# A change to a kernel

A Trainium2 kernel in raw Bass. Each change is traced through the code before it is run; then its result is given, and at the end why.

## The inputs

From the reference program:

~~~python
D_MODEL = 2048
BATCH = 1
SEQ = 256
DEPTH = 2
N_A_LAYERS = max(DEPTH // 2, 1)
N_B_LAYERS = DEPTH - N_A_LAYERS
SSM_EXPAND = 2
D_INNER = SSM_EXPAND * D_MODEL
SSM_HEAD_DIM = 64
SSM_HEADS = D_INNER // SSM_HEAD_DIM
SSM_GROUPS = 8
D_STATE = 128
D_CONV = 4
CHUNK = 128
GN = SSM_GROUPS * D_STATE
CONV_DIM = D_INNER + 2 * GN
D_IN_PROJ = D_INNER + CONV_DIM + SSM_HEADS
ATT_HEAD_DIM = 64
ATT_HEADS = D_MODEL // ATT_HEAD_DIM
KV_HEADS = 4
Q_PER_KV = ATT_HEADS // KV_HEADS
Q_WIDTH = ATT_HEADS * ATT_HEAD_DIM
KV_WIDTH = KV_HEADS * ATT_HEAD_DIM
WINDOW = 128
ROT_DIM = ATT_HEAD_DIM // 4
ROPE_THETA = 500000.0
ALPHA = (2.0 * DEPTH) ** 0.25
BETA = (8.0 * DEPTH) ** -0.25
EPS = 1e-5
DEPTH_2 = 1
N_MIXERS = 2
GRID_W = 64
NA_HEADS = 16
NA_HEAD_DIM = D_MODEL // NA_HEADS
WIN_H = 8
WIN_W = 16
ML_PROJ_FACTOR = 2
ML_INNER = ML_PROJ_FACTOR * D_MODEL
ML_HEADS = 4
ML_HEAD_DIM = ML_INNER // ML_HEADS
ML_QKV_BLOCK = 4
ML_CONV_K = 4
ML_CHUNK = 64
MLP_HIDDEN = 4 * D_MODEL
def setup_inputs(seed=0):
    out = dict(first_inputs(seed))
    for name, value in second_inputs(seed + 1).items():
        if name != "x":
            out[name + "_2"] = value
    return out
def setup_inputs(seed=0):
    import zlib
    import numpy as np
    out = dict(_drawn_inputs(seed))
    spreads = {}
    factors = {'a_conv_b': 5.252,
     'a_norm_w': 7.383,
     'kv_b': 8.0,
     'b_q_bias': 8.0,
     'b_sinks': 8.0,
     'norm_mix_2': 7.775,
     'norm_mlp_2': 9.415,
     'na_q_gain_2': 8.0,
     'na_k_gain_2': 8.0,
     'na_rel_bias_2': 2.903}
    for name, (base, spread) in spreads.items():
        noise = np.random.default_rng([zlib.crc32(name.encode()), seed]).standard_normal(out[name].shape)
        drawn = base * np.exp(spread * noise) if base else spread * noise
        out[name] = __import__('jax').numpy.asarray(drawn.astype(out[name].dtype))
    for name, factor in factors.items():
        out[name] = (out[name] * factor).astype(out[name].dtype)
    return out
~~~

## The kernel

This version passes the check below. Parts that the changes do not touch are left out, as marked.

~~~python
from contextlib import ExitStack
import numpy as np
import concourse.bass as bass
from concourse import mybir
P = 128
D = 2048
T = 256
NT = T // P
KT = D // P
ND = D // 512
D_INNER = 4096
NH_S = 64
NG = 8
HG = NH_S // NG
CONV_DIM = 6144
DT_COL = D_INNER + CONV_DIM
X_COL = D_INNER
B_COL = 2 * D_INNER
C_COL = 2 * D_INNER + NG * P
KVH = 4
QPK = 8
NAH = 16
GRID_W = 64
WIN_H = 8
WIN_W = 16
HID = 8192
QT = 4
ALPHA = float(np.float32(4.0 ** 0.25))
EPS = 1e-5
RMS_EPS = 1e-6
NEG = -1e30
NA_SCALE = float(np.float32(P ** -0.5))
QUANT = 12288.0
ALU = mybir.AluOpType
ACT = mybir.ActivationFunctionType
AX_X = mybir.AxisListType.X
# ... lines 37 to 40 left out
C_NORMW = 96
C_CONV = C_NORMW + 32
C_DTB = C_CONV + 48 * 5
C_ALOG = C_DTB + 1
C_QG = C_ALOG + 1
C_KG = C_QG + 1
C_SINK = C_KG + 1
C_DSK = C_SINK + 32
NCOL = C_DSK + NH_S
K_ID, K_TRI, K_ATT, K_FREQ = 0, 128, 512, 896
NCON = 904
def plan():
    u = []
    def b(tag, w, col):
        return [("B", tag + (i,), w, 4 * i, col) for i in range(4)]
    def out_proj(g):
        return [("B", ("ao", g, nb), "a_w_out", 4 * g, nb * 512) for nb in range(ND)]
# ... lines 58 to 87 left out
def pieces12(x, n):
    out = []
    for _ in range(n):
        step = 2.0 ** (np.floor(np.log2(abs(x))) - 11)
        p = float(np.round(x / step) * step)
        out.append(p)
        x -= p
    return out
class Lines:
    def __init__(self, nc, ctx):
        self.nc, self.ctx = nc, ctx
        self.q = {e: [] for e in ("sync", "act", "dve", "pe", "pool")}
        self.n = {}
    def sem(self, name):
        s = self.ctx.enter_context(self.nc.semaphore(name))
        self.n[name] = 0
        return (name, s)
    def put(self, eng, fn, after, sem=None, by=1):
        waits = {}
        for w in after:
            for name, s, v in (w if isinstance(w, list) else [w]):
                if v > waits.get(name, (s, 0))[1]:
                    waits[name] = (s, v)
        self.q[eng].append((fn, waits, sem, by))
        if sem is None:
            return []
        self.n[sem[0]] += by
        return [(sem[0], sem[1], self.n[sem[0]])]
    def run(self, eng, e):
        seen = {}
        for fn, waits, sem, by in self.q[eng]:
            for name, (s, v) in waits.items():
                if seen.get(name, 0) < v:
                    e.wait_ge(s, v)
                    seen[name] = v
            r = fn(e)
            if sem is not None:
                r.then_inc(sem[1], by)
def stack_kernel(nc, wst, xT, xtok, pos, cols, rows, nabias, consts, out, dbg=None, upto=None):
# ... lines 127 to 129 left out
    NU = len(units)
    scratch = nc.dram_tensor("cum_scratch", [NH_S, T], F32, kind="Internal").ap()
    with ExitStack() as ctx:
        L = Lines(nc, ctx)
        def sb(name, shape, dt=F32):
            return ctx.enter_context(nc.sbuf_tensor(name, shape, dt))
        s_raw = [L.sem(f"s_raw{i}") for i in range(3)]
        s_hi, s_lo, s_mm = L.sem("s_hi"), L.sem("s_lo"), L.sem("s_mm")
        s_act, s_dve, s_pe, s_pool = L.sem("s_act"), L.sem("s_dve"), L.sem("s_pe"), L.sem("s_pool")
# ... lines 139 to 142 left out
        A1h = sb("A1h", [P, KT, T], F32R)
        A1l = sb("A1l", [P, KT, T], F32R)
        A2h = sb("A2h", [P, KT, T], F32R)
        A2l = sb("A2l", [P, KT, T], F32R)
        XR = sb("XR", [P, NT, D])
        CO = sb("CO", [P, NCOL])
        KO = sb("KO", [P, NCON])
        SM = sb("SM", [P, 512])
        W = sb("W", [P, 11904])
        bank = [ctx.enter_context(nc.psum_tensor(f"bank{i}", [P, 512], F32)) for i in range(8)]
        def A(fn, *after):
            return L.put("act", fn, after, s_act)
        def V(fn, *after):
            return L.put("dve", fn, after, s_dve)
        def G(fn, *after):
            return L.put("pool", fn, after, s_pool)
        def M(fn, *after, sig=False):
            return L.put("pe", fn, after, s_pe if sig else None)
        def load_dma(dst, src, sem, *after):
            return L.put("sync", lambda e: e.dma_start(dst, src), after, sem, 16)
        def dma(dst, src, name, *after):
            return load_dma(dst, src, L.sem(name), *after)
        def act(out_, in_, func, *after, **kw):
            return A(lambda e: e.activation(out_, in_, func, **kw), *after)
        def tt(out_, a, b, op, *after):
            return V(lambda e: e.tensor_tensor(out_, a, b, op), *after)
        def ts(out_, a, s1, s2, op0, op1, *after):
            if s2 is None:
                return V(lambda e: e.tensor_scalar(out_, a, s1, None, op0), *after)
            return V(lambda e: e.tensor_scalar(out_, a, s1, s2, op0, op1), *after)
        def stt(out_, a, s, b, op0, op1, *after):
            return V(lambda e: e.scalar_tensor_tensor(out=out_, in0=a, scalar=s, in1=b, op0=op0, op1=op1), *after)
        def ttr(out_, a, b, scale, init, op0, op1, acc, *after):
            return V(lambda e: e.tensor_tensor_reduce(out=out_, in0=a, in1=b, scale=scale, scalar=init,
                                                      op0=op0, op1=op1, accum_out=acc), *after)
        def vcopy(out_, in_, *after):
            return V(lambda e: e.tensor_copy(out_, in_), *after)
        def transpose(out_, in_, *after, sig=False, n=P):
            return M(lambda e: e.transpose(out_, in_, KO[0:n, K_ID:K_ID + n]), *after, sig=sig)
        def mm(out_, lhsT, rhs, start, stop, *after, sig=False):
            return M(lambda e: e.matmul(out_, lhsT, rhs, start=start, stop=stop), *after, sig=sig)
        def rsqrt(dst, src, n, *after):
            return G(lambda e: e.tensor_tensor(dst, src, SM[:, S_MH:S_MH + n], ALU.pow), *after)
        S_MH = 0
        S_COS = 8
        S_SIN = 40
        S_BN = 72
        S_MV = 120
        S_RS = 124
        S_NB = 126
        S_R2 = 128
        S_SS = 130
        S_A = 132
        S_G2N, S_B2N = 160, 176
        S_T = 192
        N_SUM2 = 248 + 4
        main_free = [[], [], [], []]
        side = [bank[4 + i] for i in range(4)]
        side_free = [[] for _ in range(4)]
        nxt_bank = [0]
        nxt_side = [0]
        def side_bank():
            nxt_side[0] += 1
            return nxt_side[0] % 4
        def main_bank():
            b = nxt_bank[0] % 4
            nxt_bank[0] += 1
            return b
        k = V(lambda e: e.memset(W[:, 4096:4096 + 384], 0.0))
        for _ in range(5):
            mm(side[3][:, 0:T], W[:, 4096:4096 + P], W[:, 4096 + P:4096 + P + T], True, True, k)
        raw_tok, hi_tok, lo_tok, mm_tok, w_tok = {}, {}, {}, {}, {}
        def load(u):
            if u < NU:
                raw_tok[u] = load_dma(raw[:, u % 3, :], wst[u], s_raw[u % 3],
                                      *([hi_tok[u - 3], lo_tok[u - 3]] if u >= 3 else []))
        def hi(u):
            if u < NU and u not in hi_tok:
                s = u % 3
                hi_tok[u] = L.put("act", lambda e: e.activation(whi[:, s, :], raw[:, s, :], ACT.Copy),
                                  [raw_tok[u], mm_tok[u - 3]], s_hi)
        def lo(u):
            if u < NU and u not in lo_tok:
                s = u % 3
                lo_tok[u] = L.put("dve", lambda e: e.tensor_tensor(wlo[:, s, :], raw[:, s, :], whi[:, s, :],
                                                                   ALU.subtract),
                                  [raw_tok[u], hi_tok[u], mm_tok[u - 3]], s_lo)
                w_tok[u] = [hi_tok[u] + lo_tok[u]] * 4
        t_mh = V(lambda e: e.memset(SM[:, S_MH:S_MH + 8], -0.5))
        a1_tok = [[[], []] for _ in range(KT)]
        a2_tok = [[[], []] for _ in range(KT)]
        s_x0 = [L.sem(f"s_x0_{k}") for k in range(4)]
        s_w = [[L.sem(f"s_w{u}_{k}") for k in range(4)] for u in range(4)]
        xs_tok, w_piece = [], {}
        def load_piece(u, k):
            w_piece[u, k] = load_dma(raw[:, u % 3, k * 512:(k + 1) * 512], wst[u][:, k * 512:(k + 1) * 512], s_w[u][k],
                                     *([hi_tok[u - 3], lo_tok[u - 3]] if u >= 3 else []))
        def split_piece(u, k, high=True, low=True):
            w_in, wh, wl = (b[:, u % 3, k * 512:(k + 1) * 512] for b in (raw, whi, wlo))
            if high:
                hi_tok[u] = L.put("act", lambda e: e.activation(wh, w_in, ACT.Copy), [w_piece[u, k], mm_tok[u - 3]],
                                  s_hi)
            if low:
                lo_tok[u] = L.put("dve", lambda e: e.tensor_tensor(wl, w_in, wh, ALU.subtract),
                                  [w_piece[u, k], hi_tok[u], mm_tok[u - 3]], s_lo)
                w_tok.setdefault(u, []).append(hi_tok[u] + lo_tok[u])
        def load_x(c):
            xc_tok[c] = dma(W[:, c * 1024:(c + 1) * 1024], xT[:, c * 1024:(c + 1) * 1024], f"s_ld_x{c}")
        def stage_x(c):
            xs = W[:, c * 1024:(c + 1) * 1024]
            h = A1h[:, 4 * c:4 * c + 4, :].rearrange("p k t -> p (k t)")
            low = A1l[:, 4 * c:4 * c + 4, :].rearrange("p k t -> p (k t)")
            th = act(h, xs, ACT.Copy, xc_tok[c])
            tl = tt(low, xs, h, ALU.subtract, xc_tok[c], th)
            for k in range(4 * c, 4 * c + 4):
                a1_tok[k] = [th + tl] * 2
            x_staged.extend(th + tl)
        mm_tok[-1] = mm_tok[-2] = mm_tok[-3] = []
        xc_tok, x_staged = {}, []
        for k in range(4):
            xs_tok.append(load_dma(W[:, k * T:(k + 1) * T], xT[:, k * T:(k + 1) * T], s_x0[k]))
            load_piece(0, k)
        for c in (1, 2):
# ... lines 266 to 269 left out
        for k in range(4):
            x_in = W[:, k * T:(k + 1) * T]
            th = act(A1h[:, k, :], x_in, ACT.Copy, xs_tok[k])
            split_piece(0, k, low=False)
            tl = tt(A1l[:, k, :], x_in, A1h[:, k, :], ALU.subtract, xs_tok[k], th)
            split_piece(0, k, high=False)
            a1_tok[k] = [th + tl] * 2
        for k in range(4):
            load_piece(3, k)
# ... lines 279 to 289 left out
        def load_residual():
            for t in range(NT):
                tk = dma(XR[:, t, :], xtok[:, t, :], f"s_ld_xr{t}")
                for nb in range(ND):
                    xr_tok[t][nb] = tk
        def signalled(fn, after=()):
            return L.put("pe", fn, after, s_mm)
        def a_unit(u, b, ah, al, toks):
            s = u % 3
            o = bank[b][:, 0:T]
            for k in range(KT):
                wh, wl = whi[:, s, k * P:(k + 1) * P], wlo[:, s, k * P:(k + 1) * P]
                w = [w_tok[u][k // 4]] + toks[k] + ([main_free[b]] if k == 0 else [])
                mm(o, wh, ah[:, k, :], k == 0, False, *w)
                mm(o, wh, al[:, k, :], False, False)
                if k < KT - 1:
                    mm(o, wl, ah[:, k, :], False, False)
                else:
                    mm_tok[u] = signalled(lambda e: e.matmul(o, wl, ah[:, k, :], start=False, stop=True))
            return [mm_tok[u]]
        def b_half(u, t, b, ah, al, kt0, toks, first, last, ks=range(4)):
            s = u % 3
            o = bank[b][:, :]
            for k in ks:
                h, low = ah[:, kt0 + k, t * P:(t + 1) * P], al[:, kt0 + k, t * P:(t + 1) * P]
                wh, wl = whi[:, s, k * 512:(k + 1) * 512], wlo[:, s, k * 512:(k + 1) * 512]
                w = [w_tok[u][k], toks[kt0 + k][t]]
                if k == 0 and first:
                    w.append(main_free[b])
                mm(o, h, wh, first and k == 0, False, *w)
                mm(o, low, wh, False, False)
                if k < 3:
                    mm(o, h, wl, False, False)
                else:
                    done = signalled(lambda e, o=o, h=h, wl=wl: e.matmul(o, h, wl, start=False, stop=last))
                    if t == 1:
                        mm_tok[u] = done
                    return done
        def add_to_residual(nb, t, b, done, scale=1.0, factor=None):
            x = XR[:, t, nb * 512:(nb + 1) * 512]
            if factor is not None:
                k = stt(x, bank[b][:, :], factor[:, t:t + 1], x, ALU.mult, ALU.add, done, xr_tok[t][nb], r3_tok[0])
            elif scale == 1.0:
                k = tt(x, bank[b][:, :], x, ALU.add, done, xr_tok[t][nb])
            else:
                k = stt(x, x, scale, bank[b][:, :], ALU.mult, ALU.add, done, xr_tok[t][nb])
            main_free[b] = k
            xr_tok[t][nb] = k
        bn_tok = [[None] * ND for _ in range(NT)]
        def bn_piece(nb, t):
            bn_tok[t][nb] = V(lambda e: e.bn_stats(out=SM[:, S_BN + t * 24 + nb * 6:S_BN + t * 24 + nb * 6 + 6],
                                                   in_=XR[:, t, nb * 512:(nb + 1) * 512]), xr_tok[t][nb])
        ss_tok = [[None] * ND for _ in range(NT)]
        def square_piece(nb, t, junk, *after):
            ss_tok[t][nb] = act(junk, XR[:, t, nb * 512:(nb + 1) * 512], ACT.Square, xr_tok[t][nb], *after,
                                accum_out=SM[:, S_A + 4 * t + nb:S_A + 4 * t + nb + 1])
        def rms_rstd(t, dst, eps):
            k = V(lambda e: e.tensor_reduce(SM[:, S_SS + t:S_SS + t + 1], SM[:, S_A + 4 * t:S_A + 4 * t + 4],
                                            axis=AX_X, op=ALU.add), *ss_tok[t])
            k = ts(SM[:, S_SS + t:S_SS + t + 1], SM[:, S_SS + t:S_SS + t + 1], 1.0 / D, eps, ALU.mult, ALU.add, k)
            return rsqrt(SM[:, dst + t:dst + t + 1], SM[:, S_SS + t:S_SS + t + 1], 1, k, t_mh)
        tr_tok = [None] * ND
        class Turner:
            def __init__(self, norm, src, g, b, wtmp, *after):
                self.norm_piece, self.src, self.g, self.b, self.after = norm, src, g, b, after
                self.tmp = [W[:, wtmp + i * 512:wtmp + (i + 1) * 512] for i in range(2)]
                self.free = [[], []]
                self.n_tok = {}
            def norm(self, n):
                if n < 2 * ND:
                    self.n_tok[n] = self.norm_piece(n // 2, n % 2)
            def turn(self, n):
                c, t = n // 2, n % 2
                tmp = self.tmp[t]
                self.e = []
                for pr in range(2):
                    b = (2 * n + pr) % 4
                    for i in range(2):
                        f = (2 * pr + i) * P
                        pt = transpose(side[b][:, i * P:(i + 1) * P], self.src(t, c)[:, f:f + P], self.n_tok[n],
                                       side_free[b], t_ko, sig=True)
                    for i in range(2):
                        k = 4 * c + 2 * pr + i
                        o, x = tmp[:, (2 * pr + i) * P:(2 * pr + i + 1) * P], side[b][:, i * P:(i + 1) * P]
                        e = self.affine(o, x, k, pr == 1, pt, self.free[t])
                    side_free[b] = e
                    self.e += e
                tr_tok[c] = pt
            def affine(self, o, x, k, on_act, *after):
                g, b = self.g[:, k:k + 1], self.b[:, k:k + 1] if self.b is not None else None
                if on_act:
                    return act(o, x, ACT.Identity, *after, *self.after, scale=g, bias=0.0 if b is None else b)
                if b is None:
                    return ts(o, x, g, None, ALU.mult, ALU.bypass, *after, *self.after)
                return ts(o, x, g, b, ALU.mult, ALU.add, *after, *self.after)
            def halve(self, n):
                c, t = n // 2, n % 2
                tmp = self.tmp[t].rearrange("p (k c) -> p k c", k=4)
                h, low = A1h[:, 4 * c:4 * c + 4, t * P:(t + 1) * P], A1l[:, 4 * c:4 * c + 4, t * P:(t + 1) * P]
                th = act(h, tmp, ACT.Copy, self.e)
                tl = tt(low, tmp, h, ALU.subtract, th, self.e)
                self.free[t] = tl
                for k in range(4 * c, 4 * c + 4):
                    a1_tok[k][t] = th + tl
            def norms(self, c):
                for t in range(NT):
                    self.norm(2 * c + t)
            def quarter(self, c):
                if c >= ND:
                    return
                for pr in range(2):
                    n = 2 * c + pr
                    bk = side[n % 4]
                    for i in range(2):
                        for t in range(NT):
                            pt = transpose(bk[:, i * T + t * P:i * T + (t + 1) * P],
                                           self.src(t, c)[:, (2 * pr + i) * P:(2 * pr + i + 1) * P],
                                           self.n_tok[2 * c + t], side_free[n % 4], sig=True)
                    for i in range(2):
                        k = 4 * c + 2 * pr + i
                        e = self.affine(self.tmp[pr][:, i * T:(i + 1) * T], bk[:, i * T:(i + 1) * T], k,
                                        pr == 1 or c == 1, pt, self.free[pr])
                    side_free[n % 4] = e
                    k = 4 * c + 2 * pr
                    tmp = self.tmp[pr].rearrange("p (k c) -> p k c", k=2)
                    th = act(A1h[:, k:k + 2, :], tmp, ACT.Copy, e)
                    tl = tt(A1l[:, k:k + 2, :], tmp, A1h[:, k:k + 2, :], ALU.subtract, th, e)
                    self.free[pr] = tl
                    a1_tok[k] = a1_tok[k + 1] = [th + tl] * 2
                tr_tok[c] = pt
        def ln_stats(t):
            k = V(lambda e: e.bn_aggr(out=SM[:, S_MV + 2 * t:S_MV + 2 * t + 2],
                                      in_=SM[:, S_BN + 24 * t:S_BN + 24 * t + 24]), *bn_tok[t])
            k = ts(SM[:, S_RS + t:S_RS + t + 1], SM[:, S_MV + 2 * t + 1:S_MV + 2 * t + 2], EPS, None,
                   ALU.add, ALU.bypass, k)
            stat_tok[t] = rsqrt(SM[:, S_RS + t:S_RS + t + 1], SM[:, S_RS + t:S_RS + t + 1], 1, k, t_mh)
        def ln_chunk(c, t):
            x = XR[:, t, c * 512:(c + 1) * 512]
            if t == 1 or c == 0:
                k = ts(x, x, SM[:, S_MV + 2 * t:S_MV + 2 * t + 1], SM[:, S_RS + t:S_RS + t + 1],
                       ALU.subtract, ALU.mult, stat_tok[t], xr_tok[t][c])
            else:
                if c == 1:
                    mean_tok[0] = stt(SM[:, S_NB + t:S_NB + t + 1], SM[:, S_MV + 2 * t:S_MV + 2 * t + 1], -1.0,
                                      SM[:, S_RS + t:S_RS + t + 1], ALU.mult, ALU.mult, stat_tok[t])
                k = act(x, x, ACT.Identity, stat_tok[t], mean_tok[0], xr_tok[t][c],
                        scale=SM[:, S_RS + t:S_RS + t + 1], bias=SM[:, S_NB + t:S_NB + t + 1])
            xr_tok[t][c] = k
            return k
        stat_tok = [None, None]
        mean_tok = [None]
        def layernorm(g, b, wtmp, *after):
            return Turner(ln_chunk, lambda t, c: XR[:, t, c * 512:(c + 1) * 512], g, b, wtmp, *after)
        def affine_residual(layer, wrow, wjunk, *after):
            srow = [L.sem(f"s_row{layer}_{i}") for i in range(2)]
            junk_free = []
            ld = {}
            def rowload(c, *free):
                i = c % 2
                for n in range(2):
                    r = 2 * layer + n
                    ld[c] = load_dma(W[:, wrow + i * 1024 + n * 512:wrow + i * 1024 + (n + 1) * 512],
                                     rows[r:r + 1, c * 512:(c + 1) * 512].partition_broadcast(P), srow[i], *free)
            rowload(0, *after)
            rowload(1, *after)
            yield
            for c in range(ND):
                i = c % 2
                g_r = W[:, wrow + i * 1024:wrow + i * 1024 + 512]
                b_r = W[:, wrow + i * 1024 + 512:wrow + i * 1024 + 1024]
                last = []
                for t in range(NT):
                    x = XR[:, t, c * 512:(c + 1) * 512]
                    m = tt(x, x, g_r, ALU.mult, ld[c], xr_tok[t][c], tr_tok[c])
                    m = tt(x, b_r, x, ALU.add, m)
                    xr_tok[t][c] = m
# ... lines 466 to 477 left out
        W_CUM, W_E = 0, 2048
        W_XDT, W_XD, W_ZS, W_Y = 5120, 6144, 7168, 8192
        W_CBM, W_XF = 9216, 9600
        W_DTS = 11136
# ... lines 482 to 493 left out
            def late(banks, done):
                ps = bank[banks[0]]
                k = act(xf[slot], ps[:, 0:T], ACT.Identity, done[0], xf_free[slot], t_co, x_staged,
                        scale=CO[:, c0 + 3:c0 + 4], bias=CO[:, c0 + 4:c0 + 5])
                for j in (1, 2, 3):
                    k = stt(xf[slot][:, j:], ps[:, 0:T - j], CO[:, c0 + 3 - j:c0 + 4 - j], xf[slot][:, j:],
                            ALU.mult, ALU.add, k, done[0])
                main_free[banks[0]] = k
                def post():
                    xf_tok[slot] = act(xf[slot], xf[slot], ACT.Silu, k)
                return post
            return late
        def dt_stage(banks, done):
# ... lines 507 to 533 left out
            k1 = ts(dh, dl, QUANT, None, ALU.add, ALU.bypass, k)
            k1 = ts(dh, dh, QUANT, None, ALU.subtract, ALU.bypass, k1)
            k = tt(dl, dl, dh, ALU.subtract, k, k1)
            k1 = V(lambda e: e.tensor_tensor_scan(ch, dh, dh, 0.0, ALU.add, ALU.bypass), k1)
            k2 = V(lambda e: e.tensor_tensor_scan(cl, dl, dl, 0.0, ALU.add, ALU.bypass), k)
            cum_dram.append(dma(scratch, ch, "s_cumst", k1))
            yield
            k3 = act(u, cl, ACT.Exp, k2, scale=-1.0)
# ... lines 542 to 544 left out
            yield
            for i, (src, kk) in enumerate(((dt, k3), (a, k4), (ch, k1))):
                for t in range(NT):
                    o = side[1][:, (2 * i + t) * n:(2 * i + t + 1) * n]
                    pt = transpose(o, src[:, t * P:(t + 1) * P], kk, t_ko, side_free[1], sig=True, n=n)
            yield
            k = vcopy(W[:, W_DTS:W_DTS + 384], side[1][:, 0:384], pt)
            side_free[1] = k
            dts_tok.append(k)
        def per_head(ap):
            return ap.unsqueeze(2).broadcast_to([P, HG, 64])
        def cum_load(g):
            if g < NG:
                cum_tok[g] = dma(W[:, W_CUM:W_CUM + 2048],
                                 scratch.rearrange("h t -> (h t)").unsqueeze(0)[:, g * 2048:(g + 1) * 2048]
                                 .partition_broadcast(P), f"s_cum{g}", cum_dram[0], cum_free[0], x_staged)
        cum_tok = {}
        cum_free = [[]]
        def ssd(g):
            cum = W[:, W_CUM:W_CUM + 2048]
            E = W[:, W_E:W_E + 3072]
# ... lines 566 to 569 left out
            def differences(heads):
                for h in heads:
                    c = W_DTS + 256 + g * HG + h
                    act(E[:, h * 384:h * 384 + T], cum[:, h * T:(h + 1) * T], ACT.Relu,
                        cum_tok[g], dts_tok[0], m_free[0], scale=-1.0, bias=W[:, c:c + 1])
                    dif[h] = act(E[:, h * 384 + T:(h + 1) * 384], cum[:, h * T + P:(h + 1) * T], ACT.Relu,
                                 scale=-1.0, bias=W[:, c + 64:c + 65])
                    cum_free[0] = dif[h]
            def decays(hh):
                e4 = E[:, hh * 1536:(hh + 1) * 1536]
                return act(e4, e4, ACT.Exp, dif[4 * hh + 3], scale=-1.0)
            def masked(hh, e):
                m = E[:, hh * 1536:(hh + 1) * 1536].rearrange("p (h c) -> p h c", h=4)
                return tt(m, m, mask_t.unsqueeze(1).broadcast_to([P, 4, 384]), ALU.mult, e, kcb)
            def heads_out(hh, m):
                for h in range(4 * hh, 4 * hh + 4):
                    xdt = [W[:, W_XDT + t * 512 + h * 64:W_XDT + t * 512 + (h + 1) * 64] for t in range(NT)]
                    mh = E[:, h * 384:(h + 1) * 384]
                    mm(side[0][:, h * 64:(h + 1) * 64], mh[:, 0:P], xdt[0], True, True,
                       m, xd_tok[0], xd_tok[1], side_free[0], side_free[1])
                    mm(side[1][:, h * 64:(h + 1) * 64], mh[:, P:T], xdt[0], True, False)
                    k = mm(side[1][:, h * 64:(h + 1) * 64], mh[:, T:384], xdt[1], False, True, sig=True)
                return k
            def by_head(ap):
                return ap.rearrange("p (h c) -> p h c", h=HG)
            y = [W[:, W_Y + t * 512:W_Y + (t + 1) * 512] for t in range(NT)]
            for step_n in range(13 + late):
                differences(plan_dif.get(step_n, ()))
                if step_n == (5 if g == 1 else 3):
                    bk = 2
                    mm(side[bk][:, 0:T], xf[0][:, 0:P], xf[1], True, True, xf_tok[0], xf_tok[1], side_free[bk])
                    pt = mm(side[bk][:, T:T + P], xf[0][:, P:T], xf[1][:, P:T], True, True, sig=True)
                    xf_free[0] = xf_free[1] = pt
                    kcb = side_free[bk] = tt(mask_t, side[bk][:, 0:384], tri, ALU.mult, pt, t_ko, cbm_free[0])
# ... lines 604 to 710 left out
        SMR = sb("SMR", [P, 16], F32R)
        rope_tok = []
        rope_last = [[]]
        def rope(x, nh, *after):
            x16 = x[:, :, :, 0:16]
            u = SM[:, 256:256 + 32 * nh].rearrange("p (t h c) -> p t h c", t=NT, h=nh)
            cs = SM[:, S_COS:S_COS + 32].rearrange("p (t o c) -> p t o c", t=NT, o=1).broadcast_to([P, NT, nh, 16])
            sn = SM[:, S_SIN:S_SIN + 32].rearrange("p (t o c) -> p t o c", t=NT, o=1).broadcast_to([P, NT, nh, 16])
            k1 = tt(u[:, :, :, 0:8], x16[:, :, :, 8:16], sn[:, :, :, 0:8], ALU.mult, rope_tok[0], rope_last[0], *after)
            k2 = tt(u[:, :, :, 8:16], x16[:, :, :, 0:8], sn[:, :, :, 8:16], ALU.mult)
            k = tt(x16, x16, cs, ALU.mult, k1, k2)
            rope_last[0] = tt(x16, x16, u, ALU.add, k)
            return rope_last[0]
        W_KT, W_V, W_QTK, W_QT, W_O, W_GS = 0, 1024, 1536, 2560, 3584, 4608
        W_S, W_QB, W_KVB = 6656, 10880, 11392
        W_KD = 9728
# ... lines 727 to 736 left out
        def start_attention():
            k = tr_tok[0]
            att["kvb"] = dma(W[:, W_KVB:W_KVB + 512], rows[5:6, 0:512].partition_broadcast(P), "s_kvb", k)
            att["qb"] = load_dma(W[:, W_QB:W_QB + 512], rows[4:5, 0:512].partition_broadcast(P), s_qb, k)
        def kv_evac(t):
            def f(b, done):
                k_in = bank[b][:, 0:256].rearrange("p (h c) -> p h c", h=KVH)
                v_in = bank[b][:, 256:512].rearrange("p (h c) -> p h c", h=KVH)
                kb = W[:, W_KVB:W_KVB + 256].rearrange("p (h c) -> p h c", h=KVH)
                vb = W[:, W_KVB + 256:W_KVB + 512].rearrange("p (h c) -> p h c", h=KVH)
                att["kd"][t] = tt(kd[:, t, :, 0, :], k_in, kb, ALU.add, done, att["kvb"])
                att["v"][t] = tt(vk[:, t, :, :], v_in, vb, ALU.add, done)
                main_free[b] = att["v"][t]
                if t == 1:
                    spawn("kT", k_turn())
            return f
        def k_turn():
            k = rope(kd[:, :, :, 0, :], KVH, att["kd"][0], att["kd"][1])
            k = vcopy(kd[:, :, :, 1, :], kd[:, :, :, 0, :], k)
            yield
            for i in range(2):
                for h in (2 * i, 2 * i + 1):
                    for t in range(NT):
                        pt = transpose(side[2 + i][:, (h % 2) * T + t * P:(h % 2) * T + (t + 1) * P],
                                       kd[:, t, h, :, :].rearrange("p w c -> p (w c)"), k, side_free[2 + i], sig=True)
                dst = kT[:, 2 * i:2 * i + 2, :].rearrange("p h t -> p (h t)")
                att["kT"] = side_free[2 + i] = act(dst, side[2 + i][:, :], ACT.Copy, pt)
            att["kd_free"] = pt
        def q_evac(j, t):
            def f(b, done):
                att["q"][t] = tt(qtk[:, t, :], bank[b][:, :], W[:, W_QB:W_QB + 512], ALU.add, done, att["qb"],
                                 att["q_free"])
                main_free[b] = att["q"][t]
                if t == 1:
                    if j + 1 < KVH:
                        att["qb"] = load_dma(W[:, W_QB:W_QB + 512],
                                             rows[4:5, (j + 1) * 512:(j + 2) * 512].partition_broadcast(P), s_qb,
                                             att["q"][0], att["q"][1])
                    spawn(f"att{j}", attention(j))
            return f
        S_M, S_SUM, S_ESK = 200, 216, 232
        def attention(j):
# ... lines 779 to 790 left out
            S = W[:, W_S:W_S + 3072].rearrange("p (h c) -> p h c", h=QPK)
            cuts = ((0, P), (P, 384))
            mt, neg, e, pv = {}, {}, {}, {}
            def scores(hh):
# ... lines 795 to 811 left out
                att["qT_free"] = ps
            def two(col, r):
                return SM[:, col:col + 16].rearrange("p (c h) -> p c h", c=2)[:, :, 2 * r:2 * r + 2]
            def exps(r):
# ... lines 816 to 827 left out
            def normalised(r):
                sums = two(S_SUM, r)
                kr = tt(sums, sums, two(S_ESK, r), ALU.add, e[r, "x"])
                kr = V(lambda e_: e_.reciprocal(sums, sums), kr)
                for h in (2 * r, 2 * r + 1):
                    for c, (a, b) in enumerate(cuts):
                        k = ts(S[:, h, a:b], S[:, h, a:b], SM[:, S_SUM + 8 * c + h:S_SUM + 8 * c + h + 1], None,
                               ALU.mult, ALU.bypass, kr)
                    e[h] = k
                att["m_free"][r] = k
            def turn(r):
                for h in (2 * r, 2 * r + 1):
                    bk = side_bank()
                    for i in range(3):
                        pt = transpose(side[bk][:, i * P:(i + 1) * P], S[:, h, i * P:(i + 1) * P], e[h],
                                       side_free[bk], sig=True)
                    if h % 2:
                        k = vcopy(S[:, h, :], side[bk][:, 0:384], pt)
                    else:
                        k = act(S[:, h, :], side[bk][:, 0:384], ACT.Copy, pt)
                    pv[h] = side_free[bk] = k
            def values(r):
                bk = side_bank()
                two = ((2 * r, 0), (2 * r + 1, 64))
                w = [pv[2 * r], pv[2 * r + 1], att["v"][0], att["v"][1], side_free[bk]]
                for h, c in two:
                    mm(side[bk][c:c + 64, 0:T], vk[:, 0, j, :], S[:, h, 0:T], True, False, *w)
                for h, c in two:
                    po = mm(side[bk][c:c + 64, P:T], vk[:, 1, j, :], S[:, h, T:384], False, True, sig=True)
                att["S_free"][2 * r] = att["S_free"][2 * r + 1] = po
                side_free[bk] = att["o"][j, r] = act(oT[:, r, :], side[bk][:, 0:T], ACT.Copy, po, att["o_free"][r // 2])
# ... lines 859 to 875 left out
        def g_evac(j, i):
            def late(banks, done):
                att["gs"][j, i] = act(gs[j % 2][:, i, :], bank[banks[0]][:, 0:T], ACT.Silu, done[0],
                                      att["gs_free"][j % 2])
                main_free[banks[0]] = att["gs"][j, i]
                if i == 3 and j < KVH - 1:
                    spawn(f"gt{j}", gate_stage(j))
            return late
        def gated(j, i):
            two = gs[j % 2][:, i:i + 2, :]
            k = tt(two, oT[:, i:i + 2, :], two, ALU.mult, *[att[n][j, r] for n in ("o", "gs") for r in (i, i + 1)])
            att["o_free"][i // 2] = k
            yield
            kk = 4 * j + i
            th = act(A2h[:, kk:kk + 2, :], two, ACT.Copy, k)
            tl = tt(A2l[:, kk:kk + 2, :], two, A2h[:, kk:kk + 2, :], ALU.subtract, th, k)
            a2_tok[kk] = a2_tok[kk + 1] = [th + tl] * 2
            att["gs_free"][j % 2] = th + tl
        def gate_stage(j):
            yield
            drain(f"att{j}")
            yield from gated(j, 0)
            yield
            yield from gated(j, 2)
        N_V, N_K, N_Q, N_KT, N_QT, N_S, N_PT, N_B, N_J = 0, 2048, 3072, 4096, 5120, 6144, 8192, 9216, 11264
# ... lines 901 to 909 left out
        N_SS, N_RR, N_M, N_SUM = 200, 216, 232, 240
        S_QGS, S_R2SQ = 248, 250
        def bias_load(h):
            i = h % 4
            na["bias", h] = load_dma(W[:, N_B + i * 512:N_B + (i + 1) * 512],
                                     nabias[h].rearrange("p t c -> p (t c)"), s_nb[i], na["b_free"][i], tr_tok[0])
        def start_neighbour():
            for h in range(4):
                bias_load(h)
            na["qgs"] = ts(SM[:, S_QGS:S_QGS + 1], CO[:, C_QG:C_QG + 1], NA_SCALE, None, ALU.mult, ALU.bypass, t_co)
        def rms_of_x2():
            k = [rms_rstd(t, S_R2, RMS_EPS) for t in range(NT)]
            yield
            na["r2"] = k[0] + k[1]
            na["r2sq"] = tt(SM[:, S_R2SQ:S_R2SQ + 2], SM[:, S_R2:S_R2 + 2], SM[:, S_R2:S_R2 + 2], ALU.mult, *k)
# ... lines 925 to 980 left out
        def neighbour(j):
# ... lines 982 to 984 left out
            S = [W[:, N_S + i * 512:N_S + (i + 1) * 512] for i in range(4)]
            PT = [W[:, N_PT + i * 512:N_PT + (i + 1) * 512] for i in range(2)]
# ... lines 987 to 1007 left out
            def exps(h):
                for t in range(NT):
                    c = 2 * h + t
                    k = act(S[h][:, t * T:(t + 1) * T], S[h][:, t * T:(t + 1) * T], ACT.Exp, sm[h],
                            bias=SM[:, N_M + c:N_M + c + 1], accum_out=SM[:, N_SUM2 + c:N_SUM2 + c + 1])
                ex[h] = k
# ... lines 1014 to 1073 left out
        M_TMP, M_R, M_H, M_HB = 2048, 4096, 5120, 6144
# ... lines 1075 to 1093 left out
        def upb_evac(t):
            hb = W[:, M_HB + t * 512:M_HB + (t + 1) * 512]
            def f(b, done):
# ... lines 1097 to 1099 left out
                def turned():
                    yield
                    for i in range(4):
                        pt = transpose(side[t][:, i * P:(i + 1) * P], hb[:, i * P:(i + 1) * P], k, side_free[t], sig=True)
                    ps = side[t][:, :].rearrange("p (k c) -> p k c", k=4)
                    h, low = A2h[:, 0:4, t * P:(t + 1) * P], A2l[:, 0:4, t * P:(t + 1) * P]
                    th = act(h, ps, ACT.Copy, pt)
                    tl = tt(low, ps, h, ALU.subtract, th)
                    side_free[t] = tl
                    for i in range(4):
                        a2_tok[i][t] = th + tl
                spawn(f"upb{t}", turned())
            return f
        def up_evac(i):
            def late(banks, done):
# ... lines 1115 to 1120 left out
                def post():
                    th = act(A2h[:, i, :], hh, ACT.Copy, k)
                    tl = tt(A2l[:, i, :], hh, A2h[:, i, :], ALU.subtract, th)
                    h_free[i % 4] = tl
                    a2_tok[i] = [th + tl] * 2
                return post
            return late
        return_taps = []
        def tap(name, ap, *after):
            if dbg and name in dbg:
                return_taps.append(dma(dbg[name], ap, "s_dbg_" + name, *after))
        gens = {}
        def spawn(name, gen):
            gens[name] = gen
        def step(only=None):
            for n in list(gens) if only is None else [n for n in only if n in gens]:
                try:
                    next(gens[n])
                except StopIteration:
                    del gens[n]
        def drain(name):
            if name in gens:
                for _ in gens.pop(name):
                    pass
        def handlers(tag):
            kind = tag[0]
            if kind == "dt":
                def late(banks, done):
                    spawn("dt", dt_stage(banks, done))
                    next(gens["dt"])
# ... lines 1151 to 1162 left out
                def ev(t):
                    def f(b, done):
                        zs_tok[t] = act(zs[:, t, :], bank[b][:, :], ACT.Silu, done, zs_free[t], x_staged)
                        main_free[b] = zs_tok[t]
                    return f
                return dict(acts="a1", ev=ev, n=4)
            if kind == "ao":
                g, nb = tag[1], tag[2]
                def ev(t):
                    def f(b, done):
                        add_to_residual(nb, t, b, done, ALPHA if g == 0 else 1.0)
                        if nb == ND - 1 and t == 1:
                            a2_free[g % 2] = done
                        return stats_post(nb, t, "ln") if g == NG - 1 else None
                    return f
                return dict(acts="a2", kt0=4 * (g % 2), ev=ev, n=1, before=[f"ssd{g}"])
# ... lines 1179 to 1185 left out
            if kind == "q":
                j = tag[1]
                h = dict(acts="a1", ev=lambda t: q_evac(j, t), n=4)
                if tag[1:] == (0, 0):
                    h["start"] = lambda: spawn("aff0", affine_residual(0, W_S, None, tr_tok[ND - 1]))
                return h
            if kind == "g":
                return dict(acts="a1", late=g_evac(tag[1], tag[2]))
            if kind in ("bo", "no"):
                nb, i = tag[1], tag[2]
                def ev(t):
                    def f(b, done):
                        add_to_residual(nb, t, b, done, ALPHA if kind == "bo" else 1.0)
                        return stats_post(nb, t, "ln" if kind == "bo" else "rms")
                    return f
                h = dict(acts="a2", ev=ev, n=4)
                if nb == 0:
                    h["before"] = [f"att{i}", f"gt{i}", f"gate0"] if kind == "bo" else [f"na{i}"]
                return h
            if kind in ("nv", "nk", "nq"):
# ... lines 1206 to 1208 left out
                    def pre():
                        k1 = tt(SM[:, S_G2N:S_G2N + 16], CO[:, C_LNG1:C_LNG1 + 16], CO[:, C_NMIX:C_NMIX + 16],
                                ALU.mult, t_co)
                        k2 = tt(SM[:, S_B2N:S_B2N + 16], CO[:, C_LNB1:C_LNB1 + 16], CO[:, C_NMIX:C_NMIX + 16],
                                ALU.mult, t_co)
                        return layernorm(SM[:, S_G2N:S_G2N + 16], SM[:, S_B2N:S_B2N + 16], N_PT, k1, k2)
# ... lines 1215 to 1217 left out
                if tag == ("nv", 0, 3):
                    def aff():
                        yield from affine_residual(1, N_S, N_J, tr_tok[ND - 1])
                        yield from rms_of_x2()
                    h["start"] = lambda: spawn("r2", aff())
                return h
            if kind == "upb":
                return dict(acts="a1", ev=upb_evac, n=4)
            if kind == "up":
                return dict(acts="a1", late=up_evac(tag[2]))
            if kind == "down":
                sq, nb = tag[1], tag[2]
                def ev(t):
                    def f(b, done):
                        add_to_residual(nb, t, b, done, factor=SM[:, S_R2SQ:S_R2SQ + 2])
                        if sq == QT - 1:
                            load_dma(out[t][:, nb * 512:(nb + 1) * 512], XR[:, t, nb * 512:(nb + 1) * 512], s_out,
                                     xr_tok[t][nb])
                    return f
                return dict(acts="a2", ev=ev, n=4)
            raise AssertionError(tag)
        def stats_post(nb, t, which):
            class Post:
                def __call__(self):
                    if which == "ln":
                        bn_piece(nb, t)
                    elif t == 1:
                        spawn(f"x3_{nb}", mlp_operand(nb))
                def more(self):
                    if nb == ND - 1:
                        ln_stats(t)
            return Post()
        pending = []
        turner = None
        nblk = []
        for u in range(NU):
            kind, tag = units[u][0], units[u][1]
            h = handlers(tag)
            nxt = handlers(units[u + 1][1]) if u + 1 < NU else {}
            a, toks = ((A1h, A1l), a1_tok) if h["acts"] == "a1" else ((A2h, A2l), a2_tok)
            posts = [f() for f in pending]
            pending = []
            if "pre" in h:
                turner.turn(0)
                for _ in range(5):
                    mm(side[3][:, 0:T], KO[:, 0:P], KO[:, 0:T], True, True, side_free[3])
                for p in posts:
                    p()
                    p.more()
                turner.halve(0)
                turner.norm(2)
                hi(u + 2)
                turner.norm(1)
                turner.norm(3)
                nblk = [main_bank(), main_bank()]
                b_half(u, 0, nblk[0], *a, 0, toks, True, False, ks=(0,))
                turner.turn(1)
                b_half(u, 0, nblk[0], *a, 0, toks, True, False, ks=(1, 2, 3))
                turner.halve(1)
                lo(u + 1)
                turner.quarter(1)
                turner.norms(2)
                b_half(u, 1, nblk[1], *a, 0, toks, True, False)
                lo(u + 2)
                load(u + 4)
                load(u + 5)
                step()
                continue
            if u == 1:
                for k in range(4):
                    split_piece(3, k)
            hi(u + 2)
            if "pre" not in nxt and not (turner and tag[-1] < 3):
                lo(u + 2)
            if u == 6:
                load_residual()
            for p in posts:
                if p:
                    p()
            for n in h.get("before", ()):
                drain(n)
            if "start" in h:
                h["start"]()
            if kind == "A":
                b = main_bank()
                done = a_unit(u, b, *a, toks)
                pending.append(lambda h=h, b=b, done=done: h["late"]([b], done))
            else:
                n = h["n"]
                i = tag[-1] if n == 4 else 0
                if i == 0:
                    nblk = [main_bank(), main_bank()]
                kt0 = h.get("kt0", 4 * i)
                first, last = i == 0, i == n - 1
                if u == 0:
                    for k in range(4):
                        for t in range(NT):
                            b_half(u, t, nblk[t], *a, kt0, toks, first, last, ks=(k,))
                else:
                    done0 = b_half(u, 0, nblk[0], *a, kt0, toks, first, last)
                    if last:
                        p = h["ev"](0)(nblk[0], done0)
                        if p:
                            p()
                            if "pre" in nxt:
                                p.more()
                        if "pre" in nxt:
# ... lines 1325 to 1333 left out
                    if last:
                        pending.append(lambda h=h, b=nblk[1], done=done1: h["ev"](1)(b, done))
                        if "pre" not in nxt:
                            turner = None
# ... lines 1338 to 1349 left out
        if L.n["s_out"]:
            return_taps.append([(s_out[0], s_out[1], L.n["s_out"])])
        for n in return_taps:
            L.put("sync", lambda e: e.nop(), [n])
        blk = ctx.enter_context(nc.Block())
        @blk.sync
        def _(e):
            L.run("sync", e)
        @blk.scalar
        def _(e):
            L.run("act", e)
        @blk.vector
        def _(e):
            L.run("dve", e)
        @blk.gpsimd
        def _(e):
            L.run("pool", e)
        @blk.tensor
        def _(e):
            L.run("pe", e)
def layout(i):
    def f(a):
        return np.asarray(a)
# ... lines 1373 to 1376 left out
    for n, u in enumerate(units):
        w = weights[u[2]]
        if u[0] == "A":
            c = u[3]
            m = min(P, w.shape[1] - c)
            wst[n].reshape(P, KT, P)[:, :, :m] = w[:, c:c + m].reshape(KT, P, m).transpose(1, 0, 2)
        else:
            k, c = u[3], u[4]
            wst[n].reshape(P, 4, 512)[...] = w[k * P:(k + 4) * P, c:c + 512].reshape(4, P, 512).transpose(1, 0, 2)
# ... lines 1386 to 1390 left out
    def fcols(v):
        return v.reshape(-1, P).T
# ... lines 1393 to 1432 left out
def kernel(**inputs):
    import concourse.bacc as _bacc
    from concourse import mybir as _mybir
    from concourse.bass_utils import run_bass_kernel_spmd as _run
    nc = _bacc.Bacc("TRN2", target_bir_lowering=False, num_devices=1)
    arrays = layout(inputs)
    args = [nc.dram_tensor(k, a.shape, _mybir.dt.from_np(a.dtype), kind="ExternalInput").ap()
            for k, a in arrays.items()]
    out = nc.dram_tensor("out", (NT, P, D), _mybir.dt.float32, kind="ExternalOutput").ap()
    stack_kernel(nc, *args, out)
    r = _run(nc, [arrays], core_ids=[0])
    return r.results[0]["out"].reshape(1, T, D)
~~~

## The check

Each version is built for the chip and then run in the instruction-level simulator with its race detector on. The run must end, and the outputs must be finite and agree with the reference within bounds. A version can fail by a data race, a semaphore race, a deadlock, NaN or inf, wrong values, a read of memory that it has not written, or a refusal by the build. The simulator fills memory that was never written with NaN and refuses most reads of bytes that still belong to an earlier tile.

## Change 1, to the kernel above

~~~diff
--- before.py
+++ after.py
@@ -397,26 +397,34 @@
             def quarter(self, c):
                 if c >= ND:
                     return
+                pt = []
+                for i in range(4):
+                    n = (2 * c + i % 2) % 4
+                    for t in range(NT):
+                        tr_tok[c] = transpose(side[n][:, (i // 2) * T + t * P:(i // 2) * T + (t + 1) * P],
+                                              self.src(t, c)[:, i * P:(i + 1) * P],
+                                              self.n_tok[2 * c + t], side_free[n] if i < 2 else [], sig=True)
+                    pt.append(tr_tok[c])
+                e = [None] * 4
+                for i in range(4):
+                    n, half, pr = (2 * c + i % 2) % 4, i // 2, i // 2
+                    e[i] = self.affine(self.tmp[pr][:, (i % 2) * T:(i % 2 + 1) * T],
+                                       side[n][:, half * T:(half + 1) * T], 4 * c + i, i % 2 == 1 or c == 1,
+                                       pt[i], self.free[pr])
+                    if i == 3:
+                        side_free[(2 * c) % 4], side_free[(2 * c + 1) % 4] = e[2], e[3]
+                    if i == 1 or i == 3:
+                        k = 4 * c + 2 * pr
+                        two = self.tmp[pr].rearrange("p (k c) -> p k c", k=2)
+                        th = act(A1h[:, k:k + 2, :], two, ACT.Copy, e[i - 1], e[i])
+                        a1_tok[k] = a1_tok[k + 1] = [th] * 2
                 for pr in range(2):
-                    n = 2 * c + pr
-                    bk = side[n % 4]
-                    for i in range(2):
-                        for t in range(NT):
-                            pt = transpose(bk[:, i * T + t * P:i * T + (t + 1) * P],
-                                           self.src(t, c)[:, (2 * pr + i) * P:(2 * pr + i + 1) * P],
-                                           self.n_tok[2 * c + t], side_free[n % 4], sig=True)
-                    for i in range(2):
-                        k = 4 * c + 2 * pr + i
-                        e = self.affine(self.tmp[pr][:, i * T:(i + 1) * T], bk[:, i * T:(i + 1) * T], k,
-                                        pr == 1 or c == 1, pt, self.free[pr])
-                    side_free[n % 4] = e
                     k = 4 * c + 2 * pr
-                    tmp = self.tmp[pr].rearrange("p (k c) -> p k c", k=2)
-                    th = act(A1h[:, k:k + 2, :], tmp, ACT.Copy, e)
-                    tl = tt(A1l[:, k:k + 2, :], tmp, A1h[:, k:k + 2, :], ALU.subtract, th, e)
+                    two = self.tmp[pr].rearrange("p (k c) -> p k c", k=2)
+                    th = a1_tok[k][0]
+                    tl = tt(A1l[:, k:k + 2, :], two, A1h[:, k:k + 2, :], ALU.subtract, th, e[2 * pr], e[2 * pr + 1])
                     self.free[pr] = tl
                     a1_tok[k] = a1_tok[k + 1] = [th + tl] * 2
-                tr_tok[c] = pt
         def ln_stats(t):
             k = V(lambda e: e.bn_aggr(out=SM[:, S_MV + 2 * t:S_MV + 2 * t + 2],
                                       in_=SM[:, S_BN + 24 * t:S_BN + 24 * t + 24]), *bn_tok[t])
@@ -1266,7 +1274,6 @@
                     p.more()
                 turner.halve(0)
                 turner.norm(2)
-                hi(u + 2)
                 turner.norm(1)
                 turner.norm(3)
                 nblk = [main_bank(), main_bank()]
@@ -1276,6 +1283,7 @@
                 turner.halve(1)
                 lo(u + 1)
                 turner.quarter(1)
+                hi(u + 2)
                 turner.norms(2)
                 b_half(u, 1, nblk[1], *a, 0, toks, True, False)
                 lo(u + 2)
~~~

### Trace

1. Hunks in order.
- Hunk 1, `quarter`, transposes: block `i` (0..3) of chunk `c` now goes to `side[(2c + i%2) % 4]`, columns `(i//2)*T + t*P`. It waits on `side_free[n]` only for `i < 2`. `pt[i]` is the `s_pe` token of block `i`.
- Hunk 1, affines: `e[i]` reads `side[n][:, half*T:(half+1)*T]`, writes `tmp[i//2]` half `i%2`, runs on ACT when `i % 2 == 1 or c == 1`, and waits on `pt[i]` and `self.free[pr]`. `side_free` of the two banks is set to `e[2]`, `e[3]`. The `A1h` copy waits on `e[i-1]`, `e[i]`.
- Hunk 1, last loop: the `A1l` subtract on DVE, `self.free[pr]`, `a1_tok`.
- Hunks 2 and 3: `hi(u + 2)` moves from before `turner.norm(1)` to after `turner.quarter(1)`. This touches the ACT queue order, `s_hi` and `whi[:, s]`.

2. Indices, with T = 256 and P = 128. The printed call is `turner.quarter(1)`, so c = 1 and the banks are side[2] and side[3], which are bank6 and bank7.
- i=0: side[2], columns 0:128 and 128:256.
- i=1: side[3], columns 0:256.
- i=2: side[2], columns 256:512.
- i=3: side[3], columns 256:512.

The source columns are `i*P`, and the scale index is `4*c + i`. `tmp[0]` holds blocks 0 and 1, `tmp[1]` holds blocks 2 and 3, and these go to `A1h[:, 4:6]` and `A1h[:, 6:8]`. The affine of block i reads columns `half*T`, the ones its transposes wrote. The data mapping is correct, and every byte read has a writer in this call.

3. Semaphore values on `s_pe`. Each of the eight transposes has `sig=True`. With base value p, `pt[0] = p+2`, `pt[1] = p+4`, `pt[2] = p+6`, `pt[3] = p+8`. In the old code both blocks of a bank were transposed first, and both affines waited on the final `pt` of that bank (the fourth transpose). No reader entered a bank while PE still had writes to make there.

4. Can the reader of block 0 be in side[2] while PE writes block 2 there? `e[0]` waits on `pt[0]` = p+2, on `self.free[0]` (the DVE token of `halve(0)`) and on `self.after`. It reads side[2][:, 0:256].
- The transposes of i=2 are numbers p+5 and p+6 and write side[2][:, 256:512].
- Their waits are `self.n_tok[2*c + t]` and `side_free[n] if i < 2 else []`, which is an empty list here.
- `n_tok[2]` and `n_tok[3]` come from `turner.norm(2)` and `turner.norm(3)`, issued before `quarter(1)`, so they are earlier than `e[0]`.

Nothing makes PE wait for `e[0]`, and `e[0]` does not wait for p+6. The ACT read (c == 1) and the PE writes are unordered in both directions, in one bank, on all 128 partitions and so all four quadrants.

5. Does the disjoint column range excuse it? The Trainium skill, "PSUM — Partial Sum Buffer", states that a different address in the same bank and quadrant still collides. Any two of TensorE, ScalarE and VectorE there raise `PSUM_COLLISION`, and the guard has to be by bank and quadrant rather than by address. Step 4 is therefore a PSUM bank conflict.

6. The same question for side[3]. `e[1]` waits on p+4 and reads columns 0:256. The i=3 transposes (p+7, p+8) write columns 256:512 with no wait on `e[1]`. For c = 1, `e[1]` follows `e[0]` on ACT, and that adds no `s_pe` value above p+4. This is a second unordered pair.

7. Could an indirect chain carry p+6 or more to ACT before `e[0]`? It would need an ACT instruction ahead of `e[0]` that waits on a later PE token, or on a token of another engine or a DMA that was itself behind one. The ACT instructions ahead are those of `halve(1)`, `turn(1)` and the norms, all traced before these transposes exist, so their tokens are at most p. The `seen` map in `run` holds only values already waited for. No such chain can be formed.

8. Other values of c. The calls for c = 2 and c = 3 fall in lines left out, so their placement is not traced. By the printed formula c = 2 uses side[0] and side[1], with i = 0, 2 on DVE and i = 1, 3 on ACT. Each bank has one reading engine, so DVE and ACT do not meet in a bank. The PE write against the first-half read repeats there in the same form.

9. Release tokens. `side_free` gets `e[2]` for the even bank and `e[3]` for the odd bank. In each bank both reads are on the same engine, and the token is the later value of that engine's counting semaphore. `s_act >= e[2]` implies that `e[0]` has also incremented. The next PE writer of the bank is held until both reads are counted.

10. SBUF `tmp` and `A1`. Both affines into `tmp[pr]` wait on `self.free[pr]`, the previous `tl`, which itself waited on the previous `th`. The `A1h` copy waits on both affines of its pair. `tl` waits on `th`, `e[2*pr]` and `e[2*pr+1]`. `th = a1_tok[k][0]` returns the token list stored in the earlier loop, and `th + tl` concatenates as before. `tr_tok[c]` ends at p+8, the last transpose, as in the old code. These accesses are ordered.

11. Operands. The transposes, `activation` and `tensor_scalar` keep their old shapes ([128, 128] writes, [128, 256] reads), and `activation` and `tensor_scalar` read one PSUM input each. No tensor or semaphore is added, so the build has no new ground for refusal in these lines.

12. The moved `hi(u + 2)`. It waits on `raw_tok[u+2]` and `mm_tok[u-1]`, both defined before this unit. Its users are `lo(u + 2)` and `load(u + 5)` (which takes `hi_tok[u+2]`), and both still come after it in trace order. `lo(u + 1)` needs `hi_tok[u+1]`, made one unit earlier.
- Is there a cycle? `hi(u+2)` waits on PE work of unit u-1, which is ahead of the quarter transposes in the PE queue.
- The quarter's ACT instructions wait on transposes whose own waits are earlier norms and `side_free` tokens from `turn(1)`.

All waits point backwards in trace order, so no deadlock arises.

13. Weighing. The values, indices, release tokens and the moved `hi` all close on explicit waits. One fault stays open: the `[]` given to the transposes for `i >= 2`, together with the per-block wait `pt[i]`, leaves the read of the first half of a side bank unordered with PE's writes to its second half. The missing order is structural and holds on every schedule. It is first met at the first `quarter(1)`, between `e[0]` on ACT and transposes p+5 and p+6 in side[2], with side[3] next. The version is expected to fail as a PSUM bank conflict reported by the race detector.

Verdict before the run: it fails with a data race (chance of passing: 10 in 100).

### Result

The version failed with a data race.

~~~text
PsumBankConflict: PSUM bank conflict (core 0): Activation READ(bank6) and the earlier PE WRITE(bank6) both use PSUM bank 6, partitions 0-31, and nothing orders them: the earlier instruction is PE instruction #4266 and engine Activation is only synchronized with PE instructions through #4262.
Prior Instruction I-12031 :  PE Matmult out=[dt.float32@bank6_set+384:[[512, 128], [1, 128]]] in=[dt.float32@KO_set:[[904, 128], [1, 128]], dt.float32@XR_set+2816:[[4096, 128], [1, 128]]] start_tensor_calc=True stop_tensor_calc=True is_transpose=True tile_size=(128, 128) tile_position=(0, 0)  update:S[s_pe]++1
Current Instruction I-2038 : ACT Activation wait:S[s_pe]>=216 out=[dt.float32@W_set+8704:[[11904, 128], [1, 256]]] in=[dt.float32@bank6_set:[[512, 128], [1, 256]], dt.float32@CO_set+20:[[468, 128], [1, 1]], dt.float32@CO_set+4:[[468, 128], [1, 1]], 0] func=ActivationFunctionType.Identity  update:S[s_act]++1
~~~

## Trying a fix

Step 4 found it: ACT's block-0 read of bank6 waits for s_pe 216, p+2 (PE #4262), while PE #4266, p+6, writes column 384 for block 2. Those transposes take `[]`; they need `e[i - 2]`, which keeps the per-block waits. Step 6's side[3] pair is cured too.

~~~diff
--- before.py
+++ after.py
@@ -398,5 +398,5 @@
                 if c >= ND:
                     return
-                pt = []
+                pt, e = [], [None] * 4
                 for i in range(4):
                     n = (2 * c + i % 2) % 4
@@ -404,8 +404,6 @@
                         tr_tok[c] = transpose(side[n][:, (i // 2) * T + t * P:(i // 2) * T + (t + 1) * P],
                                               self.src(t, c)[:, i * P:(i + 1) * P],
-                                              self.n_tok[2 * c + t], side_free[n] if i < 2 else [], sig=True)
+                                              self.n_tok[2 * c + t], side_free[n] if i < 2 else e[i - 2], sig=True)
                     pt.append(tr_tok[c])
-                e = [None] * 4
-                for i in range(4):
                     n, half, pr = (2 * c + i % 2) % 4, i // 2, i // 2
                     e[i] = self.affine(self.tmp[pr][:, (i % 2) * T:(i % 2 + 1) * T],
~~~

Joining the loops creates `e[0]` and `e[1]` before the transposes that now wait on them, and leaves every engine's queue order unchanged. PE enters a second half only after the first half was read. Waits still point backwards in trace order, so no deadlock follows; no semaphore, tile or count is added. The remaining risk is a second conflict hidden behind the first, perhaps at a left-out call of `quarter`, and it looks small. Chance of passing: 90 in 100.

The patched version passed the check.

The patched version passes, and the patch cures the fault in both side banks: PE enters a second half after the first half was read. It keeps the alternating banks, the per-block waits `pt[i]` and the moved `hi(u + 2)`, and gives up PE writing block 2 while block 0 of the same bank is still read, and block 3 while block 1 is, which the bank rule forbids. It was not run on a chip, and no hunk was tested alone.

## Why change 1 failed

The rule comes from the Trainium skill, "PSUM — Partial Sum Buffer": two engines in one bank and quadrant collide even at disjoint columns. On a chip an overlap raises `PSUM_COLLISION` and the read can return wrong data (not run), so the harm is real. Before the change both blocks of a bank were transposed first, and both affines waited on the bank's final `pt`, so PE had no write left to make there when a reader entered.

The trace in hindsight. Step 4 decided it, and step 5 supplied the bank and quadrant rule. Both parts of step 13's account hold: an order on either side, a wait of PE on the first read or a later token for the reader, would close the pair, and the patched version supplies the first. The second pair of step 6 was not reported by the run, and the patched version orders it as well. Step 8 rested on calls in left-out lines and said so. The patched version keeps the moved `hi(u + 2)` of step 12, and its pass agrees that no deadlock arises, for the simulator only.

To carry over. When a change interleaves PE writes across PSUM banks and narrows a reader's wait to its own block, list for each bank and quadrant that the reader touches every PE write issued after the awaited token. Each needs an order with the reader, even at disjoint columns of the same quadrant.
